# A change to a kernel

A Trainium2 kernel in raw Bass. Each change is traced through the code before it is run; then its result is given, and at the end why.

## The inputs

From the reference program:

~~~python
D_MODEL = 1024
BATCH = 1
SEQ = 512
DEPTH = 2
N_MIXERS = 4
DN_ALPHA = (2.0 * DEPTH) ** 0.25
DN_BETA = (8.0 * DEPTH) ** -0.25
LN_EPS = 1e-5
GDN_HEADS = 8
GDN_DK = D_MODEL // GDN_HEADS
GDN_DV = D_MODEL // GDN_HEADS
GDN_CONV = 4
GDN_CHUNK = 64
RET_HEADS = 4
RET_DK = D_MODEL // RET_HEADS
RET_DV = 2 * D_MODEL // RET_HEADS
RET_CHUNK = 128
RET_ROPE_BASE = 10000.0
GMLP_CHUNK = 128
GMLP_WIDTH = 2 * D_MODEL
GMLP_GROUPS = 8
SB_HEADS = 16
SB_DH = D_MODEL // SB_HEADS
SB_BLOCK = 128
FFN_HIDDEN = ((8 * D_MODEL // 3 + 255) // 256) * 256
FFN_CONV = 3
F32 = jnp.float32
DEPTH_2 = 1
HG_HEADS = 4
HG_HD = 128
HG_WIDTH = HG_HEADS * HG_HD
HG_CHUNK = 64
NSA_HEADS = 8
NSA_KV_HEADS = 2
NSA_HD = 64
NSA_GROUP = NSA_HEADS // NSA_KV_HEADS
NSA_WIDTH = NSA_HEADS * NSA_HD
NSA_KV_WIDTH = NSA_KV_HEADS * NSA_HD
N_BRANCH = 3
CMP_BLOCK = 32
CMP_STRIDE = 16
CMP_HIDDEN = 256
SLC_BLOCK = 64
SLC_TOPK = 16
SLC_Q_CHUNK = 64
WIN = 512
WIN_Q_BLOCK = 128
ROPE_DIM = NSA_HD // 4
def setup_inputs(seed=0):
    out = dict(first_inputs(seed))
    for name, value in second_inputs(seed + 1).items():
        if name != "x":
            out[name + "_2"] = value
    return out
def setup_inputs(seed=0):
    import zlib
    import numpy as np
    out = dict(_drawn_inputs(seed))
    spreads = {}
    factors = {'cond_b': 8.0,
     'ada_b': 4.429,
     'ffn_conv_b': 8.0,
     'gdn_norm_w': 8.0,
     'norm1_g_2': 6.833,
     'hg_norm_g_2': 22.073,
     'q_norm_g_2': 93.804,
     'k_norm_g_2': 30.593,
     'pe_cmp_2': 200.0,
     'norm2_g_2': 20.198,
     'conv_b_2': 20.775}
    for name, (base, spread) in spreads.items():
        noise = np.random.default_rng([zlib.crc32(name.encode()), seed]).standard_normal(out[name].shape)
        drawn = base * np.exp(spread * noise) if base else spread * noise
        out[name] = __import__('jax').numpy.asarray(drawn.astype(out[name].dtype))
    for name, factor in factors.items():
        out[name] = (out[name] * factor).astype(out[name].dtype)
    return out
~~~

## The kernel

This version passes the check below. Parts that the changes do not touch are left out, as marked.

~~~python
from contextlib import ExitStack
import numpy as np
import concourse.bass as bass
from concourse import mybir
ACT = mybir.ActivationFunctionType
ALU = mybir.AluOpType
F32 = mybir.dt.float32
I32 = mybir.dt.int32
AX = mybir.AxisListType.X
P = 128
D = 1024
T = 512
KC = D // P
NT = T // P
# ... lines 15 to 23 left out
NH, NG, ND = 8, 2, 64
CB, CS = 32, 16
SUB = 4
NCMP = (T - CB) // CS + 1
# ... lines 28 to 35 left out
        self.n, self.plan, self.engine = 0, plan, engine
    def tick(self, *name):
        self.n += 1
        if name:
            self.plan[(self.engine, *name)] = self.n
        return 1
# ... lines 42 to 74 left out
def program(nc, dr, out, plan):
    loads = load_order()
    load_at = {key: n for n, key in enumerate(loads)}
    with ExitStack() as ctx:
        def sb(name, shape, dt=F32):
# ... lines 80 to 82 left out
        B = [ctx.enter_context(nc.psum_tensor(f"bank{i}", [P, 512], F32)) for i in range(8)]
        B4 = [b[:, :].rearrange("p (i c) -> p i c", c=P) for b in B]
        pe_done, act_done, dve_done, pool_done = (sem(n) for n in ("pe_done", "act_done", "dve_done", "pool_done"))
# ... lines 86 to 100 left out
        PE, AC, DV, PO = (Steps(plan, e) for e in ("pe", "act", "dve", "pool"))
        DONE = {"pe": pe_done, "act": act_done, "dve": dve_done, "pool": pool_done}
        def at(*name):
            return plan.get(name, 1)
        ring = sb("ring", [P, SLOTS, SLOT])
        XT = sb("XT", [P, KC, T])
        HT = sb("HT", [P, KC, T])
        arena = sb("arena", [P, 26000])
        ident = sb("ident", [P, P])
# ... lines 110 to 114 left out
        mod = sb("mod", [P, 3, 48])
# ... lines 116 to 124 left out
        small = sb("small", [P, 64])
        rqk = sb("rqk", [P, 16])
        comb_v = sb("comb_v", [P, 4, KC])
        def region(offset, *shape):
            size = int(np.prod(shape))
            v = arena[:, offset:offset + size]
            if len(shape) == 2:
                v = v.rearrange("p (a b) -> p a b", b=shape[1])
            if len(shape) == 3:
                v = v.rearrange("p (a b c) -> p a b c", b=shape[1], c=shape[2])
            return v
# ... lines 136 to 139 left out
        def begin(eng, me, stage):
            n = stages.index(stage) if stage in stages else (stages.append(stage) or len(stages) - 1)
            if n and eng is not None:
                for other, steps in (("pe", PE), ("act", AC), ("dve", DV), ("pool", PO)):
                    v = plan.get((other, "end", stages[n - 1]), 0)
                    if v:
                        eng.wait_ge(DONE[other], v)
# ... lines 147 to 192 left out
            nc.vector.tensor_scalar(mod1[:, i, c:c + 16], mod[:, i, c:c + 16], 1.0, None, ALU.add).then_inc(dve_done, DV.tick("mod", i, c + 16))
# ... lines 194 to 204 left out
        before, bias1 = small[:, 56:64], small[:, 48:56]
# ... lines 206 to 244 left out
        def act_first(act):
# ... lines 246 to 251 left out
            wide = before.rearrange("p (k o) -> p k o", o=1).to_broadcast([P, KC, 32])
# ... lines 253 to 326 left out
        GDN_BANK = {4: 0, 5: 1, 0: 4, 1: 5, 2: 6, 6: 0, 3: 4, 7: 1}
        AHEAD_OUT = 4
        def out_weights(pe, tag, n, k):
            v = slot_of(pe, (tag, k // 4))
            c = (k % 4) * D + n * P
            return v[:, c:c + P]
# ... lines 333 to 336 left out
        def gdn_ahead(pe, s0, s1):
            for s in range(s0, s1):
# ... lines 339 to 354 left out
                if k == 6 and n < AHEAD_OUT:
                    ins.then_inc(pe_done, PE.tick("gdn_out", "ahead", n))
        def dve_ahead(dve, tag, i, n, bank):
            g = mod1 if i < 2 else mod
            dve.wait_ge(pe_done, at("pe", tag, "ahead", n))
            dve.wait_ge(pool_done, at("pool", "gdn", "scaled", KC - 1))
            nc.vector.scalar_tensor_tensor(out=XT[:, n, :], in0=B[bank][:, :], scalar=g[:, i, 16 + n:17 + n], in1=XT[:, n, :],
                                           op0=ALU.mult, op1=ALU.add).then_inc(dve_done, DV.tick(tag, "ahead", n))
        def pe_gdn_out(pe):
# ... lines 364 to 368 left out
            for m, n in enumerate(OUT_ORDER):
                bank = GDN_BANK[n]
                if n in (4, 5):
                    ins = out_steps(pe, tag, n, bank, src, 7, 8, False, True)
                elif n < AHEAD_OUT:
                    if n == 3:
                        pe.wait_ge(dve_done, at("dve", tag, "res", 0))
                    ins = out_steps(pe, tag, n, bank, src, 7, 8, True, True)
                else:
                    pe.wait_ge(dve_done, at("dve", tag, "res", n - 2))
                    ins = out_steps(pe, tag, n, bank, src, 0, 8, True, True)
                ins.then_inc(pe_done, PE.tick(tag, "proj", n))
            used((tag, 0))
            used((tag, 1))
            pe_sums(pe, tag, OUT_ORDER[-1], True)
# ... lines 384 to 401 stand in the diff
            nc.tensor.matmul(B[3][:, cols], ones[:, 1, :], sq_sum[:, cols], start=True, stop=False)
            pe.wait_ge(act_done, at("act", tag, "square", c, KC - 1))
            nc.tensor.matmul(B[3][:, cols], ones[:, 1, :], squares[(KC - 1) % 2][:, cols], start=False, stop=True)\
# ... lines 405 to 408 left out
        def act_mix_out(act):
            tag, norm, keep = "mix_out", "norm5", up_hooks(act, 2)
            begin(act, "act", tag)
            def square(c, n):
                cols = HALVES[c]
                act.wait_ge(dve_done, at("dve", tag, "res", c, n))
                if n >= 2:
                    act.wait_ge(dve_done, at("dve", tag, "sq_sum", c, max(n - 2, 1)))
                nc.scalar.activation(squares[n % 2][:, cols], XT[:, n, cols], ACT.Square).then_inc(act_done, AC.tick(tag, "square", c, n))
            def root(c):
                cols = HALVES[c]
# ... lines 420 to 444 left out
            for n in range(1, KC):
                shifted(1, n)
# ... lines 447 to 461 stand in the diff
                    dve.wait_ge(act_done, at("act", tag, "square", c, n))
                    if n > 1:
# ... lines 464 to 466 left out
            def normed(c, n):
                cols = HALVES[c]
                if n == 0:
                    dve.wait_ge(act_done, at("act", norm, "rstd", c))
# ... lines 471 to 477 stand in the diff
                    second()
# ... lines 479 to 485 stand in the diff
            DV.mark("end", tag)
            begin(None, None, norm)
# ... lines 488 to 492 left out
        def pe_sums(pe, tag, last_chunk, has_mean, has_squares=True):
# ... lines 494 to 499 left out
            if has_mean:
                pe.wait_ge(dve_done, at("dve", tag, "res", last_chunk))
                nc.tensor.matmul(B[2][:, :], ones[:, 1, :], XT[:, last_chunk, :], start=False, stop=True)
# ... lines 503 to 507 left out
        def act_residual(act, tag, order):
            begin(act, "act", tag)
            for m, n in enumerate(order):
                act.wait_ge(dve_done, at("dve", tag, "res", n))
# ... lines 512 to 526 left out
        HALVES = (slice(0, TH), slice(TH, T))
# ... lines 528 to 604 left out
        def pe_down(pe, i, has_mean, has_squares=True):
# ... lines 606 to 614 left out
            for p in range(KC // 2):
# ... lines 616 to 626 left out
                def m4():
# ... lines 628 to 820 left out
        def dve_layer_norm(dve, tag, stats, which, i, sc, sh, scaled):
# ... lines 822 to 831 left out
            parts = [(0, n, n + 1) for n in range(4)] + [(0, 4, 6), (0, 6, 8)] + [(1, n, n + 2) for n in range(0, KC, 2)]
            def wide(v, part):
# ... lines 834 to 908 left out
        def pool_layer_norm(pool, tag, after="modulated"):
# ... lines 910 to 979 left out
        def dve_up(dve, i):
# ... lines 981 to 1014 left out
            def ada(j, half):
                first_blocks = {1: (0, 0, 2), 2: (0, 2, 5), 3: (0, 5, 8), 7: (1, 0, 4), 8: (1, 4, 8)}
                step = 2 * j + half - 1
# ... lines 1018 to 1106 left out
            nc.vector.tensor_scalar(mod1[:, i, c0:c1], mod[:, i, c0:c1], 1.0, None, ALU.add).then_inc(dve_done, DV.tick("mod", i, c1))
# ... lines 1108 to 1201 left out
        def pe_gdn(pe):
# ... lines 1203 to 1279 left out
            for h in range(GH):
# ... lines 1281 to 1290 left out
                def ahead(n0, n1):
                    if h + 2 < GH:
                        pe_steps(pe, h + 2, GDN_AHEAD[n0], GDN_AHEAD[n1])
                    elif h + 1 == GH:
                        gdn_ahead(pe, 28 + n0, 28 + n1)
                    elif n0 >= 6:
                        gdn_ahead(pe, 2 * n0 - 12, 2 * n1 - 12)
# ... lines 1298 to 1882 left out
            def scaled(n):
                if n == 0:
                    pool.wait_ge(act_done, at("act", "gdn", "input", 7))
                nc.gpsimd.tensor_scalar(XT[:, n, :], XT[:, n, :], ALPHA, None, ALU.mult).then_inc(pool_done, PO.tick("gdn", "scaled", n))
# ... lines 1887 to 1950 left out
        def pe_out(pe, p, name, fresh=True):
# ... lines 1952 to 1988 left out
            for k in range(8):
                if name == "M2" and p == 0 and k >= 4:
                    pe.wait_ge(dve_done, at("dve", "ret", "out", RH - 1, k - 4))
                last = nc.tensor.matmul(out_, w[:, k, :], x[:, k, :], start=(first and fresh and k == 0), stop=(k == 7),
                                        skip_group_check=not (first and fresh))
# ... lines 1994 to 2148 left out
        def pe_ret(pe):
# ... lines 2150 to 2157 left out
            def product(kind, h, a, name, out_, A, X, cols, first, fresh=True, inputs=None):
                for k in range(4):
# ... lines 2160 to 2162 left out
                    if kind == "v":
                        left, right = X[:, k, cols + a * P:cols + (a + 1) * P], A[:, k, :]
                    else:
                        left, right = A[:, k, :], X[:, k, cols:cols + TH]
# ... lines 2167 to 2236 left out
            for h in range(RH):
                X = 4 - 4 * (h % 2)
# ... lines 2239 to 2265 left out
        def dve_ret(dve):
# ... lines 2267 to 2307 left out
            def rope(h, parts=(0, 2)):
                X = 4 - 4 * (h % 2)
# ... lines 2310 to 2320 left out
            def centred(h):
                X = 4 - 4 * (h % 2)
# ... lines 2323 to 2332 left out
            def scaled(h):
                dve.wait_ge(act_done, at("act", "ret", "std", h))
                for c in range(4):
                    nc.vector.tensor_tensor(OT_r[:, 4 * h + c, :], OT_r[:, 4 * h + c, :], R["rs"], ALU.mult).then_inc(dve_done, DV.tick())
# ... lines 2337 to 2356 left out
            for h in range(RH):
                X = 4 - 4 * (h % 2)
# ... lines 2359 to 2429 left out
        def act_keep_ret(act, name, kind, h, a, before):
# ... lines 2431 to 2433 left out
            src, dst = (ret_places(kind, h, a)[0], ret_m1[a]) if name == "M1" else (ret_places(kind, h, a)[1], ret_m7[a])
# ... lines 2435 to 2438 left out
        def act_ret(act):
# ... lines 2440 to 2456 left out
            for h in range(RH):
                X, Y = 4 - 4 * (h % 2), 4 * (h % 2)
# ... lines 2459 to 2494 left out
        NX = region(o, 8, T); o += 8 * T
        HI = region(o, NT, T); o += NT * T
        VSW = region(o, NT, 280); o += NT * 280
# ... lines 2498 to 2513 left out
        def pe_fill(pe, steps, n):
            for step in range(steps[0], n):
                c, k = step // KC, step % KC
                kind, x = UNITS[c]
                bank = B[6 + c % 2]
# ... lines 2519 to 2538 left out
        def act_units(act, units_out, n):
            for c in range(units_out[0], n):
                kind, x = UNITS[c]
                bank = B[6 + c % 2]
# ... lines 2543 to 2550 left out
                else:
                    dst = HI[:, x, :] if kind == "i" else NX[:, x + 4 * (kind == "c"), :]
# ... lines 2553 to 2599 left out
        def dve_mix_front(dve):
            def step(ins):
                ins.then_inc(dve_done, DV.tick())
                dve.wait_ge(dve_done, DV.n)
# ... lines 2604 to 2795 left out
        def act_hg(act):
# ... lines 2797 to 2799 left out
            def exp(h, t):
                d = HD[t % 3]
                act.wait_ge(dve_done, at("dve", "hg", "diff", h, t))
                nc.scalar.activation(d, d, ACT.Exp).then_inc(act_done, AC.tick("hg", "exp", h, t))
# ... lines 2804 to 2806 left out
            for h in range(HH):
# ... lines 2808 to 2814 left out
                nc.scalar.activation(small[:, 16:20], BH[:, h, P - 1::P], ACT.Exp).then_inc(act_done, AC.tick())
                act.wait_ge(pe_done, at("pe", "hg", "task", h, NTASK - 1))
                act.wait_ge(dve_done, at("dve", "hg", "acc", h, LAST_LEVEL))
                nc.scalar.activation(hgb["KD"], B[3][:, :], ACT.Copy).then_inc(act_done, AC.tick("hg", "kd", h))
# ... lines 2819 to 2826 left out
                if h + 1 < HH:
                    exp(h + 1, 2)
# ... lines 2829 to 2836 left out
            nc.scalar.activation(VSW[:, :, 256:280], VSW[:, :, 256:280], ACT.Sigmoid).then_inc(act_done, AC.tick())
# ... lines 2838 to 2840 left out
        tan = region(work + 4 * T, T)
        XP = region(0, 2, CB, 2 * NCMP)
# ... lines 2843 to 2848 stand in the diff
        PTn = [region(o + m * 2 * T, 2, T) for m in range(2)]; o += 4 * T
        tri = region(o, T); o += T
        KCMP = region(o, 32); o += 32
        VCMP = region(o, 2, ND); o += 2 * ND
        assert o <= 26000
        SB = ((0, 1), (6, 7))
# ... lines 2855 to 2861 stand in the diff
        def half(g):
            return slice(ND * g, ND * g + ND)
        def pe_nsa(pe):
            def ahead(n, k0=0, k1=4):
                if n >= 2 and k0 == 0:
                    pe.wait_ge(dve_done, at("dve", "mix_out", "ahead", n - 2))
                ins = out_steps(pe, "mix_out", n, MIX_BANK[n], lambda c: GH_[:, c, :], k0, k1, k0 == 0, k1 == 4)
                if k1 == 4:
                    ins.then_inc(pe_done, PE.tick("mix_out", "ahead", n))
                    if n == KC - 1:
                        used(("mix_out", 0))
# ... lines 2873 to 2875 left out
            ahead(0, 0, 3)
            ahead(1, 0, 3)
# ... lines 2878 to 2880 left out
                nc.tensor.matmul(B[n % 2][:, :], headsum[:, :], sqn[n % 2], start=True, stop=True).then_inc(pe_done, PE.tick("nsa", "ss", n))
            def compress(s0, s1):
                for s in range(s0, min(s1, 2 * CB)):
                    kv, l = 1 - s // CB, s % CB
                    if l == 0:
                        pe.wait_ge(dve_done, at("dve", "nsa", "blocks", kv))
                        pe.wait_ge(pool_done, at("pool", "nsa", "zeros"))
                    w = slot_of(pe, ("cmp", kv, l // 16)).rearrange("p (l n) -> p l n", n=256)
                    last = nc.tensor.matmul(B[4 + kv][CMP_ROWS[l % 2], 0:256], XP[:, kv, l, :], w[:, l % 16, :], start=(l < 2), stop=(l >= CB - 2))
                    if l % 16 == 15:
                        last.then_inc(pe_done, PE.tick("nsa", "cmp1", kv, l // 16))
                        used(("cmp", kv, l // 16))
            ss(0)
            ahead(0, 3, 4)
            ahead(1, 3, 4)
            def rotate(n):
                pe.wait_ge(dve_done, at("dve", "nsa", "normed", n))
                nc.tensor.matmul(B[2 + n % 2][:, :], rot[:, :], NX[:, NORMED[n], :], start=True, stop=True).then_inc(pe_done, PE.tick("nsa", "rot", n))
# ... lines 2899 to 2909 stand in the diff
                    pe.wait_ge(dve_done, at("dve", "mix_out", "ahead", KC - 2))
                for hc in range(2):
                    for m in range(2):
                        last = nc.tensor.matmul(B[6][:, (2 * kv + hc) * 2 * NCMP:(2 * kv + hc + 1) * 2 * NCMP],
# ... lines 2914 to 2967 stand in the diff
                        pe.wait_ge(dve_done, at("dve", "nsa", "rotated", LAST))
# ... lines 2969 to 2983 stand in the diff
            act_root_tables()
            for n, c in enumerate(NORMED):
                if n >= 2:
                    act.wait_ge(pe_done, at("pe", "nsa", "ss", n - 2))
                nc.scalar.activation(sqn[n % 2], NX[:, c, :], ACT.Square).then_inc(act_done, AC.tick("nsa", "sq", n))
# ... lines 2989 to 2991 left out
                act_rsqrt(act, rsn[n % 2], B[n % 2][:, :], 5).then_inc(act_done, AC.tick("nsa", "std", n))
            for kv in (1, 0):
                act.wait_ge(pe_done, at("pe", "nsa", "cmp1", kv, 1))
                for m, rows_ in enumerate(CMP_ROWS):
                    ins = nc.scalar.activation(SIL[CMP_ROWS[0], 2 * kv + m, :], B[4 + kv][rows_, 0:256], ACT.Copy)
# ... lines 2997 to 3035 stand in the diff
            def step(ins):
                ins.then_inc(dve_done, DV.tick())
                dve.wait_ge(dve_done, DV.n)
            def blocks_of(kv):
                for g in range(NG):
                    for a in range(2):
                        tok = NX[half(g), 4 + kv, a * CS:a * CS + NCMP * CS].rearrange("p (n l) -> p l n", l=CS)
                        dst = XP[half(g), kv, a * CS:(a + 1) * CS, g * NCMP:(g + 1) * NCMP]
                        pos = pecmp[half(g), kv, a * CS:(a + 1) * CS].rearrange("p (l o) -> p l o", o=1).to_broadcast([ND, CS, NCMP])
                        ins = nc.vector.tensor_tensor(dst, tok, pos, ALU.add)
                ins.then_inc(dve_done, DV.tick("nsa", "blocks", kv))
            blocks_of(1)
            nc.vector.memset(tri[:, 0:3 * P], 0.0).then_inc(dve_done, DV.tick())
# ... lines 3049 to 3077 stand in the diff
                nc.vector.scalar_tensor_tensor(out=NX[:, c, :], in0=NX[:, c, :], scalar=gvec[:, 8 + GAIN[c]:9 + GAIN[c]], in1=rsn[n % 2],
                                               op0=ALU.mult, op1=ALU.mult).then_inc(dve_done, DV.tick("nsa", "normed", n))
            def rotated(n):
# ... lines 3081 to 3083 left out
                step(nc.vector.tensor_tensor(NX[:, c, :], NX[:, c, :], COSF, ALU.mult))
                nc.vector.tensor_tensor(NX[:, c, :], NX[:, c, :], tan, ALU.add).then_inc(dve_done, DV.tick("nsa", "rotated", n))
                dve.wait_ge(dve_done, DV.n)
            for n in range(len(NORMED) - 1):
                normed(n)
                rotated(n)
                if n == 0:
                    blocks_of(0)
# ... lines 3092 to 3127 stand in the diff
            for g in range(NG):
                other = (1 - g) * NCMP
# ... lines 3130 to 3140 stand in the diff
        w2c = sb("w2c", [P, 2, 2, ND])
        pecmp = sb("pecmp", [P, 2, CB])
        cmask = sb("cmask", [P, NT, 32])
# ... lines 3144 to 3299 left out
def tables():
# ... lines 3301 to 3317 left out
    last = np.arange(NCMP) * CS + CB - 1
    cm = np.zeros((P, NT, 32), f)
# ... lines 3320 to 3342 left out
def layout(x):
    f = np.float32
    t = tables()
    A = {}
# ... lines 3347 to 3359 left out
    for half in range(2):
# ... lines 3361 to 3408 left out
    nsa = w[512:].reshape(NG, 4, ND, D).transpose(1, 0, 2, 3).reshape(512, D)
    W["mix_out"] = np.stack([rows(w[:512]), rows(nsa)])
    return A, W
def kernel(**inputs):
    import concourse.bacc as bacc
    from concourse.bass_utils import run_bass_kernel_spmd
    A, W = layout({k: np.asarray(v) for k, v in inputs.items()})
# ... lines 3416 to 3429 left out
~~~

## The check

Each version is built for the chip and then run in the instruction-level simulator with its race detector on. The run must end, and the outputs must be finite and agree with the reference within bounds. A version can fail by a data race, a semaphore race, a deadlock, NaN or inf, wrong values, a read of memory that it has not written, or a refusal by the build. The simulator fills memory that was never written with NaN and refuses most reads of bytes that still belong to an earlier tile.

## Change 1, to the kernel above

~~~diff
--- before.py
+++ after.py
@@ -384,18 +384,28 @@
             pe_keep_clock(pe, 13)
         def pe_mix_out(pe):
             tag = "mix_out"
-            begin(pe, "pe", tag)
-            for c, cols in enumerate(HALVES):
+            begin(None, None, tag)
+            for c in range(2):
                 for n in range(KC):
-                    if n >= 2:
-                        pe.wait_ge(dve_done, at("dve", tag, "res", c, n - 2))
-                    bank = B[6 * c + n % 2]
-                    for k in range(4, KC):
-                        last = nc.tensor.matmul(bank[:, cols], out_weights(pe, tag, n, k), HT[:, k, cols], start=(k == 4), stop=(k == KC - 1))
-                    last.then_inc(pe_done, PE.tick(tag, "proj", c, n))
+                    if c or n >= 2:
+                        pe_mix_proj(pe, c, n)
                     if c == 1 and n == 1:
                         pe_mix_sums(pe, 0)
             used((tag, 1))
+        def pe_mix_proj(pe, c, n):
+            tag, cols = "mix_out", HALVES[c]
+            if n == 0:
+                if c == 0:
+                    pe.wait_ge(act_done, at("act", "nsa", "left"))
+                else:
+                    pe.wait_ge(act_done, at("act", "nsa", "o", 3))
+                    pe.wait_ge(dve_done, at("dve", "nsa", "o", 3))
+            if n >= 2:
+                pe.wait_ge(dve_done, at("dve", tag, "res", c, n - 2))
+            bank = B[6 * c + n % 2]
+            for k in range(4, KC):
+                last = nc.tensor.matmul(bank[:, cols], out_weights(pe, tag, n, k), HT[:, k, cols], start=(k == 4), stop=(k == KC - 1))
+            last.then_inc(pe_done, PE.tick(tag, "proj", c, n))
         def pe_mix_sums(pe, c):
             tag, cols = "mix_out", HALVES[c]
             pe.wait_ge(dve_done, at("dve", tag, "sq_sum", c, KC - 2))
@@ -447,15 +457,15 @@
             keep[(1, 5)]()
             keep[(1, 7)]()
             AC.mark("end", norm)
+        def dve_mix_residual(dve, c, n):
+            tag, cols = "mix_out", HALVES[c]
+            dve.wait_ge(pe_done, at("pe", tag, "proj", c, n))
+            nc.vector.scalar_tensor_tensor(out=XT[:, n, cols], in0=B[6 * c + n % 2][:, cols], scalar=mod[:, 2, 16 + n:17 + n], in1=XT[:, n, cols],
+                                           op0=ALU.mult, op1=ALU.add).then_inc(dve_done, DV.tick(tag, "res", c, n))
         def dve_mix_out(dve):
             tag, norm = "mix_out", "norm5"
             begin(dve, "dve", tag)
             first, second = dve_weights(dve, 2, 0)
-            def residual(c, n):
-                cols = HALVES[c]
-                dve.wait_ge(pe_done, at("pe", tag, "proj", c, n))
-                nc.vector.scalar_tensor_tensor(out=XT[:, n, cols], in0=B[6 * c + n % 2][:, cols], scalar=mod[:, 2, 16 + n:17 + n], in1=XT[:, n, cols],
-                                               op0=ALU.mult, op1=ALU.add).then_inc(dve_done, DV.tick(tag, "res", c, n))
             def add_square(c, n):
                 if 0 < n < KC - 1:
                     cols = HALVES[c]
@@ -471,7 +481,8 @@
                 nc.vector.scalar_tensor_tensor(out=HT[:, n, cols], in0=XT[:, n, cols], scalar=comb_v[:, 0, n:n + 1], in1=rstd[:, cols],
                                                op0=ALU.mult, op1=ALU.mult).then_inc(dve_done, DV.tick(norm, "normed", c, n))
             for n in range(KC):
-                residual(0, n)
+                if n >= 2:
+                    dve_mix_residual(dve, 0, n)
                 if n == 4:
                     first()
                 if n == 6:
@@ -479,7 +490,7 @@
                 add_square(0, n)
             dve_combine(dve, 5, 2, 32, 24, None)
             for n in range(KC):
-                residual(1, n)
+                dve_mix_residual(dve, 1, n)
                 if n >= 3:
                     normed(0, n - 3)
                 add_square(1, n)
@@ -2843,6 +2854,7 @@
         o = 4 * CB * NCMP
         SIL = region(o, 4, 256); o += 1024
         HID = region(o, 4, 2 * NCMP); o += 8 * NCMP
+        PTC = region(o, 2, T); o += 2 * T
         assert o <= 4 * HH * T
         o = work
         Pn = [region(o + m * 2 * T, 2 * NT, P) for m in range(3)]; o += 6 * T
@@ -2855,7 +2867,26 @@
         NORMED = [4, 0, 1, 2, 3, 6, 7]
         GAIN = {0: 0, 1: 0, 2: 0, 3: 0, 4: 1, 6: 2, 7: 3}
         SCALE = ND ** -0.5
-        ITEMS = [(r, b, i) for r in range(4) for b, i in [(0, 0)] + [(b, i) for b in (1, 2) for i in range(NT)]]
+        FULL_1, FULL_2 = ((1, 3, 0),), ((2, 3, 0),)
+        MIXED_1, MIXED, MIXED_2 = ((1, 0, 0), (1, 2, 1)), ((1, 1, 0), (2, 1, 2)), ((2, 0, 0), (2, 2, 1))
+        CMP = ("compressed",)
+        ITEMS = [(0, FULL_1), (0, MIXED_1), (None, CMP), (0, MIXED), (0, MIXED_2), (0, FULL_2)]
+        ITEMS += [(r, parts) for r in range(1, 4) for parts in (MIXED, MIXED_1, MIXED_2, FULL_1, FULL_2)]
+        N_ITEMS = len(ITEMS)
+        FIRST_OF = [min(n for n, item in enumerate(ITEMS) if item[0] == r) for r in range(4)]
+        LAST_OF = [max(n for n, item in enumerate(ITEMS) if item[0] == r) for r in range(4)]
+        LEFT_DONE = N_ITEMS - 3
+        CMP_COLS = 32
+        def cmp_scores(n, g):
+            return B[SB[n % 2][g]][:, :].rearrange("p (a c) -> p a c", c=CMP_COLS)[:, :, 0:NCMP]
+        def cmp_probs(n, g):
+            return Pn[n % 3][:, 4 * g:4 * g + 4, :].rearrange("p j (r c) -> p (j r) c", c=CMP_COLS)[:, :, 0:NCMP]
+        def cmp_rows(r):
+            return slice(CMP_COLS * r, CMP_COLS * r + NCMP)
+        def max_col(n, m, g):
+            return small[:, 32 + 4 * (n % 2) + 2 * m + g:33 + 4 * (n % 2) + 2 * m + g]
+        def sum_col(n, m, g):
+            return small[:, 40 + 4 * (n % 2) + 2 * m + g:41 + 4 * (n % 2) + 2 * m + g]
         MIX_BANK = [6, 7, 6, 7, 6, 7, 6, 3]
         MIX_AHEAD = {0: 2, 1: 3, 2: 4, 3: 5, 4: 6}
         CMP_ROWS = (slice(0, 2 * NCMP), slice(ND, ND + 2 * NCMP))
@@ -2899,11 +2930,13 @@
             LAST = len(NORMED) - 1
             for n in range(LAST):
                 ss(n + 1)
-                compress(12 * n, 12 * n + 6)
                 if n in MIX_AHEAD:
                     ahead(MIX_AHEAD[n])
-                rotate(n)
-                compress(12 * n + 6, 12 * n + 12)
+                    rotate(n)
+                    compress(12 * n, 12 * n + 12)
+                else:
+                    compress(12 * n, 12 * n + 12)
+                    rotate(n)
             for kv in (1, 0):
                 pe.wait_ge(act_done, at("act", "nsa", "halves", kv))
                 if kv:
@@ -2914,54 +2947,24 @@
                                                 SIL[CMP_ROWS[0], 2 * kv + m, hc * P:(hc + 1) * P], ident[CMP_ROWS[0], CMP_ROWS[0]],
                                                 start=(m == 0), stop=(m == 1))
             last.then_inc(pe_done, PE.tick("nsa", "hidT"))
-            pe.wait_ge(dve_done, at("dve", "nsa", "rotated", LAST - 1))
-            ahead(KC - 1, 0, 2)
-            pe.wait_ge(act_done, at("act", "nsa", "hid"))
-            for g in range(NG):
-                blk = slice(g * NCMP, (g + 1) * NCMP)
-                for hc in range(2):
-                    nc.tensor.matmul(B[4][half(g), 0:NCMP], w2c[:, 0, hc, :], HID[:, hc, blk], start=(hc == 0), stop=(hc == 1))
-                for hc in range(2):
-                    last = nc.tensor.matmul(B[5][0:NCMP, g * ND:(g + 1) * ND], HID[:, 2 + hc, blk], w2c[:, 1, hc, :],
-                                            start=(hc == 0), stop=(hc == 1))
-            last.then_inc(pe_done, PE.tick("nsa", "cmp2"))
-            rotate(LAST)
             def scores(n):
-                r, b, i = ITEMS[n]
-                if n == 0:
-                    pe.wait_ge(act_done, at("act", "nsa", "cmp2"))
+                r, parts = ITEMS[n]
                 if n >= 2:
                     pe.wait_ge(act_done, at("act", "nsa", "exp", n - 2, 1))
-                if b == 0:
+                if parts == CMP:
+                    pe.wait_ge(act_done, at("act", "nsa", "cmp2"))
                     for i in range(NT):
+                        for r in range(4):
+                            for g in range(NG):
+                                last = nc.tensor.matmul(cmp_scores(n, g)[:, 4 * i + r, :], NX[half(g), r, i * P:(i + 1) * P], KCMP[half(g), 0:NCMP],
+                                                        start=True, stop=True)
+                else:
+                    for b, i, o in parts:
                         for g in range(NG):
-                            last = nc.tensor.matmul(B4[SB[n % 2][g]][:, i, 0:NCMP], NX[half(g), r, i * P:(i + 1) * P], KCMP[half(g), 0:NCMP],
-                                                    start=True, stop=True)
-                else:
-                    for g in range(NG):
-                        last = nc.tensor.matmul(B[SB[n % 2][g]][:, 0:(i + 1) * P], NX[half(g), r, i * P:(i + 1) * P],
-                                                NX[half(g), 5 + b, 0:(i + 1) * P], start=True, stop=True)
+                            last = nc.tensor.matmul(B[SB[n % 2][g]][:, o * P:(o + i + 1) * P], NX[half(g), r, i * P:(i + 1) * P],
+                                                    NX[half(g), 5 + b, 0:(i + 1) * P], start=True, stop=True)
                 last.then_inc(pe_done, PE.tick("nsa", "score", n))
-            def values(n):
-                r, b, i = ITEMS[n]
-                pe.wait_ge(act_done, at("act", "nsa", "pt", n, 1))
-                if b == 0:
-                    if r:
-                        pe.wait_ge(dve_done, at("dve", "nsa", "o", r - 1))
-                    for g in range(NG):
-                        last = nc.tensor.matmul(B[4 + g][half(g), :], VCMP[0:NCMP, g, :], PTn[n % 2][0:NCMP, g, :], start=True, stop=True)
-                else:
-                    for j in range(i + 1):
-                        for g in range(NG):
-                            last = nc.tensor.matmul(B[4 + g][half(g), i * P:(i + 1) * P], VSW[:, j, (b - 1) * P + g * ND:(b - 1) * P + (g + 1) * ND],
-                                                    PTn[n % 2][:, g, j * P:(j + 1) * P], start=False, stop=True, skip_group_check=True)
-                last.then_inc(pe_done, PE.tick("nsa", "pv", n))
-            scores(0)
-            scores(1)
-            ahead(KC - 1, 2, 4)
-            for n, (r, b, i) in enumerate(ITEMS):
-                if n + 2 < len(ITEMS):
-                    scores(n + 2)
+            def turned(n):
                 for g in range(NG):
                     pe.wait_ge(dve_done, at("dve", "nsa", "p", n, g))
                     if n == 0:
@@ -2969,15 +2972,60 @@
                         pe.wait_ge(dve_done, at("dve", "mix_out", "ahead", KC - 1))
                     if n:
                         pe.wait_ge(act_done, at("act", "nsa", "pt", n - 1, g))
-                    for j in range(NT if b == 0 else i + 1):
-                        if b == 0:
-                            last = nc.tensor.transpose(B4[2 + g][0:NCMP, j, :], Pn[n % 3][:, 4 * g + j, 0:NCMP], ident[:, :])
-                        else:
-                            last = nc.tensor.transpose(B4[2 + g][:, j, :], Pn[n % 3][:, 4 * g + j, :], ident[:, :])
+                    for j in range(NT):
+                        last = nc.tensor.transpose(B4[2 + g][:, j, :], Pn[n % 3][:, 4 * g + j, :], ident[:, :])
                     last.then_inc(pe_done, PE.tick("nsa", "pt", n, g))
+            def compressed_values(r, first):
+                for g in range(NG):
+                    last = nc.tensor.matmul(B[4 + g][half(g), :], VCMP[cmp_rows(r), g, :], PTC[cmp_rows(r), g, :], start=first, stop=True,
+                                            skip_group_check=not first)
+                return last
+            def values(n):
+                r, parts = ITEMS[n]
+                pe.wait_ge(act_done, at("act", "nsa", "pt", n, 1))
+                if parts == CMP:
+                    compressed_values(0, False).then_inc(pe_done, PE.tick("nsa", "pv", n))
+                    return
+                if n == LEFT_DONE + 1:
+                    pe.wait_ge(act_done, at("act", "nsa", "left"))
+                if r and n == FIRST_OF[r]:
+                    pe.wait_ge(dve_done, at("dve", "nsa", "o", r - 1))
+                    pe.wait_ge(act_done, at("act", "nsa", "o", r - 1))
+                    compressed_values(r, True)
+                for m, (b, i, o) in enumerate(parts):
+                    for j in range(i + 1):
+                        for g in range(NG):
+                            first = n == 0 and m == 0 and j == 0
+                            last = nc.tensor.matmul(B[4 + g][half(g), i * P:(i + 1) * P], VSW[:, j, (b - 1) * P + g * ND:(b - 1) * P + (g + 1) * ND],
+                                                    PTn[n % 2][:, g, (o + j) * P:(o + j + 1) * P], start=first, stop=True, skip_group_check=not first)
+                last.then_inc(pe_done, PE.tick("nsa", "pv", n))
+            pe.wait_ge(act_done, at("act", "nsa", "std", LAST))
+            pe.wait_ge(dve_done, at("dve", "nsa", "rotated", LAST - 1))
+            scores(0)
+            rotate(LAST)
+            pe.wait_ge(act_done, at("act", "nsa", "hid"))
+            for g in range(NG):
+                blk = slice(g * NCMP, (g + 1) * NCMP)
+                for hc in range(2):
+                    nc.tensor.matmul(B[4][half(g), 0:NCMP], w2c[:, 0, hc, :], HID[:, hc, blk], start=(hc == 0), stop=(hc == 1))
+                for r in range(4):
+                    for hc in range(2):
+                        last = nc.tensor.matmul(B[5][cmp_rows(r), g * ND:(g + 1) * ND], HID[:, 2 + hc, blk], w2c[:, 1, hc, :],
+                                                start=(hc == 0), stop=(hc == 1))
+            last.then_inc(pe_done, PE.tick("nsa", "cmp2"))
+            scores(1)
+            ahead(KC - 1)
+            for n in range(N_ITEMS):
+                if n + 2 < N_ITEMS:
+                    if n == 1:
+                        pe.wait_ge(dve_done, at("dve", "nsa", "rotated", LAST))
+                    scores(n + 2)
+                turned(n)
                 if n:
                     values(n - 1)
-            values(len(ITEMS) - 1)
+            pe_mix_proj(pe, 0, 0)
+            pe_mix_proj(pe, 0, 1)
+            values(N_ITEMS - 1)
             PE.mark("end", "nsa")
         def act_nsa(act):
             begin(act, "act", "nsa")
@@ -2997,39 +3045,47 @@
                 ins.then_inc(act_done, AC.tick("nsa", "halves", kv))
             act.wait_ge(pe_done, at("pe", "nsa", "hidT"))
             nc.scalar.activation(HID[:, :, :], B[6][:, 0:8 * NCMP].rearrange("p (a n) -> p a n", a=4), ACT.Silu).then_inc(act_done, AC.tick("nsa", "hid"))
+            def exp(n):
+                r, parts = ITEMS[n]
+                if n >= 3:
+                    act.wait_ge(pe_done, at("pe", "nsa", "pt", n - 3, 1))
+                if parts == CMP:
+                    for g in range(NG):
+                        act.wait_ge(dve_done, at("dve", "nsa", "max", n, g))
+                        nc.scalar.activation(cmp_probs(n, g), cmp_scores(n, g), ACT.Exp, scale=SCALE).then_inc(act_done, AC.tick("nsa", "exp", n, g))
+                else:
+                    for g in range(NG):
+                        for m, (b, i, o) in enumerate(parts):
+                            act.wait_ge(dve_done, at("dve", "nsa", "max", n, g, m))
+                            nc.scalar.activation(Pn[n % 3][:, 4 * g + o:4 * g + o + i + 1, :].rearrange("p j c -> p (j c)"),
+                                                 B[SB[n % 2][g]][:, o * P:(o + i + 1) * P], ACT.Exp, scale=-1.0, bias=max_col(n, m, g),
+                                                 accum_out=sum_col(n, m, g)).then_inc(act_done, AC.tick("nsa", "exp", n, g))
+            def copied(g, r, cols):
+                return nc.scalar.activation(HT[half(g), 4 + r, cols], B[4 + g][half(g), cols], ACT.Copy)
+            exp(0)
             act.wait_ge(pe_done, at("pe", "nsa", "cmp2"))
             nc.scalar.activation(KCMP[:, 0:NCMP], B[4][:, 0:NCMP], ACT.Copy).then_inc(act_done, AC.tick())
-            nc.scalar.activation(VCMP[0:NCMP, :, :], B[5][0:NCMP, 0:2 * ND].rearrange("p (g d) -> p g d", g=2), ACT.Copy)\
-                .then_inc(act_done, AC.tick("nsa", "cmp2"))
-            def exp(n):
-                r, b, i = ITEMS[n]
-                if n >= 3:
-                    act.wait_ge(pe_done, at("pe", "nsa", "pt", n - 3, 1))
-                if b == 0:
-                    for g in range(NG):
-                        act.wait_ge(dve_done, at("dve", "nsa", "max", n, g))
-                        nc.scalar.activation(Pn[n % 3][:, 4 * g:4 * g + 4, 0:NCMP], B4[SB[n % 2][g]][:, :, 0:NCMP], ACT.Exp, scale=SCALE)\
-                            .then_inc(act_done, AC.tick("nsa", "exp", n, g))
-                else:
-                    for g in range(NG):
-                        act.wait_ge(dve_done, at("dve", "nsa", "max", n, g))
-                        c = 2 * (n % 2) + g
-                        nc.scalar.activation(Pn[n % 3][:, 4 * g:4 * g + i + 1, :].rearrange("p j c -> p (j c)"), B[SB[n % 2][g]][:, 0:(i + 1) * P],
-                                             ACT.Exp, scale=-1.0, bias=small[:, 20 + c:21 + c], accum_out=small[:, 40 + c:41 + c])\
-                            .then_inc(act_done, AC.tick("nsa", "exp", n, g))
-            exp(0)
-            for n, (r, b, i) in enumerate(ITEMS):
-                if n + 1 < len(ITEMS):
+            for r in range(4):
+                last = nc.scalar.activation(VCMP[cmp_rows(r), :, :], B[5][cmp_rows(r), 0:2 * ND].rearrange("p (g d) -> p g d", g=2), ACT.Copy)
+            last.then_inc(act_done, AC.tick("nsa", "cmp2"))
+            for n, (r, parts) in enumerate(ITEMS):
+                if n + 1 < N_ITEMS:
                     exp(n + 1)
+                if r and n == FIRST_OF[r] + 1:
+                    act.wait_ge(pe_done, at("pe", "nsa", "pv", LAST_OF[r - 1]))
+                    copied(1, r - 1, slice(0, T)).then_inc(act_done, AC.tick("nsa", "o", r - 1))
+                if n == N_ITEMS - 1:
+                    act.wait_ge(pe_done, at("pe", "nsa", "pv", LEFT_DONE))
+                    copied(0, 3, HALVES[0])
+                    copied(1, 3, HALVES[0]).then_inc(act_done, AC.tick("nsa", "left"))
                 if n >= 2:
                     act.wait_ge(pe_done, at("pe", "nsa", "pv", n - 2))
                 for g in range(NG):
                     act.wait_ge(pe_done, at("pe", "nsa", "pt", n, g))
-                    if b == 0:
-                        ins = nc.scalar.activation(PTn[n % 2][0:NCMP, g, :], B[2 + g][0:NCMP, :], ACT.Copy)
-                    else:
-                        ins = nc.scalar.activation(PTn[n % 2][:, g, 0:(i + 1) * P], B[2 + g][:, 0:(i + 1) * P], ACT.Copy)
-                    ins.then_inc(act_done, AC.tick("nsa", "pt", n, g))
+                    dst = PTC[:, g, :] if parts == CMP else PTn[n % 2][:, g, :]
+                    nc.scalar.activation(dst, B[2 + g][:, :], ACT.Copy).then_inc(act_done, AC.tick("nsa", "pt", n, g))
+            act.wait_ge(pe_done, at("pe", "nsa", "pv", N_ITEMS - 1))
+            copied(1, 3, HALVES[1]).then_inc(act_done, AC.tick("nsa", "o", 3))
             AC.mark("end", "nsa")
         def dve_nsa(dve):
             begin(dve, "dve", "nsa")
@@ -3049,29 +3105,59 @@
             nc.vector.tensor_copy(tri[:, 3 * P:4 * P], causal[:, 2, :]).then_inc(dve_done, DV.tick())
             dve_ahead(dve, "mix_out", 2, 0, MIX_BANK[0])
             dve_ahead(dve, "mix_out", 2, 1, MIX_BANK[1])
-            cm = cmask[:, :, 0:NCMP]
-            valid = cmask[:, :, 31:32].rearrange("p i o -> p (i o)")
+            cm = cmask[:, :, 0:NCMP].rearrange("p (i o) c -> p i o c", o=1).to_broadcast([P, NT, 4, NCMP])
+            valid = cmask[:, :, 31:32].to_broadcast([P, NT, 4])
             def front(n):
-                r, b, i = ITEMS[n]
+                r, parts = ITEMS[n]
                 dve.wait_ge(pe_done, at("pe", "nsa", "score", n))
-                if b == 0:
-                    S = [B4[SB[n % 2][g]][:, :, 0:NCMP] for g in range(NG)]
-                    m4 = [small[:, 24 + 4 * g:28 + 4 * g] for g in range(NG)]
+                if parts == CMP:
+                    m16 = [small[:, 16 * g:16 * g + 16] for g in range(NG)]
                     for g in range(NG):
-                        ins = nc.vector.tensor_tensor(S[g], S[g], cm, ALU.add)
+                        S = B[SB[n % 2][g]][:, :].rearrange("p (i r c) -> p i r c", r=4, c=CMP_COLS)[:, :, :, 0:NCMP]
+                        ins = nc.vector.tensor_tensor(S, S, cm, ALU.add)
                     step(ins)
                     for g in range(NG):
-                        ins = nc.vector.reduce_max(m4[g], S[g], AX)
+                        ins = nc.vector.reduce_max(m16[g], cmp_scores(n, g), AX)
                     step(ins)
                     for g in range(NG):
-                        nc.vector.tensor_tensor(S[g], S[g], m4[g].rearrange("p (i o) -> p i o", o=1).to_broadcast([P, NT, NCMP]), ALU.subtract)\
-                            .then_inc(dve_done, DV.tick("nsa", "max", n, g))
+                        wide = m16[g].rearrange("p (a o) -> p a o", o=1).to_broadcast([P, 16, NCMP])
+                        nc.vector.tensor_tensor(cmp_scores(n, g), cmp_scores(n, g), wide, ALU.subtract).then_inc(dve_done, DV.tick("nsa", "max", n, g))
                 else:
                     for g in range(NG):
-                        S, c = B[SB[n % 2][g]], 2 * (n % 2) + g
-                        nc.vector.tensor_tensor_reduce(out=S[:, 0:(i + 1) * P], in0=S[:, 0:(i + 1) * P], in1=tri[:, (3 - i) * P:4 * P],
-                                                       scale=-SCALE, scalar=3e38, op0=ALU.add, op1=ALU.min,
-                                                       accum_out=small[:, 20 + c:21 + c]).then_inc(dve_done, DV.tick("nsa", "max", n, g))
+                        for m, (b, i, o) in enumerate(parts):
+                            S = B[SB[n % 2][g]][:, o * P:(o + i + 1) * P]
+                            nc.vector.tensor_tensor_reduce(out=S, in0=S, in1=tri[:, (3 - i) * P:4 * P], scale=-SCALE, scalar=3e38, op0=ALU.add,
+                                                           op1=ALU.min, accum_out=max_col(n, m, g)).then_inc(dve_done, DV.tick("nsa", "max", n, g, m))
+            def scaled(n):
+                r, parts = ITEMS[n]
+                if parts == CMP:
+                    s32 = small[:, 0:32]
+                    dve.wait_ge(act_done, at("act", "nsa", "exp", n, 1))
+                    for g in range(NG):
+                        ins = nc.vector.reduce_sum(small[:, 16 * g:16 * g + 16], cmp_probs(n, g), AX)
+                    step(ins)
+                    step(nc.vector.reciprocal(s32, s32))
+                    s16 = [small[:, 16 * g:16 * g + 16].rearrange("p (i r) -> p i r", r=4) for g in range(NG)]
+                    for g in range(NG):
+                        ins = nc.vector.tensor_tensor(s16[g], s16[g], valid, ALU.mult)
+                    step(ins)
+                    for g in range(NG):
+                        gates = VSW[:, :, 256 + 12 * g:268 + 12 * g].rearrange("p i (r b) -> p i r b", b=3)[:, :, :, 0]
+                        ins = nc.vector.tensor_tensor(s16[g], s16[g], gates, ALU.mult)
+                    step(ins)
+                    for g in range(NG):
+                        wide = small[:, 16 * g:16 * g + 16].rearrange("p (a o) -> p a o", o=1).to_broadcast([P, 16, NCMP])
+                        nc.vector.tensor_tensor(cmp_probs(n, g), cmp_probs(n, g), wide, ALU.mult).then_inc(dve_done, DV.tick("nsa", "p", n, g))
+                else:
+                    dve.wait_ge(act_done, at("act", "nsa", "exp", n, 1))
+                    c = 40 + 4 * (n % 2)
+                    step(nc.vector.reciprocal(small[:, c:c + 2 * len(parts)], small[:, c:c + 2 * len(parts)]))
+                    for g in range(NG):
+                        head = NG * 2 * g + r
+                        for m, (b, i, o) in enumerate(parts):
+                            p = Pn[n % 3][:, 4 * g + o:4 * g + o + i + 1, :].rearrange("p j c -> p (j c)")
+                            nc.vector.tensor_scalar(p, p, sum_col(n, m, g), VSW[:, i, 256 + 3 * head + b:257 + 3 * head + b],
+                                                    ALU.mult, ALU.mult).then_inc(dve_done, DV.tick("nsa", "p", n, g))
             def normed(n):
                 c = NORMED[n]
                 dve.wait_ge(act_done, at("act", "nsa", "std", n))
@@ -3092,36 +3178,24 @@
                 if n in MIX_AHEAD:
                     dve_ahead(dve, "mix_out", 2, MIX_AHEAD[n], MIX_BANK[MIX_AHEAD[n]])
             normed(len(NORMED) - 1)
+            front(0)
             rotated(len(NORMED) - 1)
-            front(0)
-            dve_ahead(dve, "mix_out", 2, KC - 1, MIX_BANK[KC - 1])
-            for n, (r, b, i) in enumerate(ITEMS):
-                if n + 1 < len(ITEMS):
-                    front(n + 1)
-                dve.wait_ge(act_done, at("act", "nsa", "exp", n, 1))
-                if b == 0:
-                    Pc = Pn[n % 3][:, :, 0:NCMP]
-                    s8 = small[:, 32:40]
-                    step(nc.vector.reduce_sum(s8, Pc, AX))
-                    step(nc.vector.reciprocal(s8, s8))
-                    for g in range(NG):
-                        s4 = s8[:, 4 * g:4 * g + 4]
-                        step(nc.vector.tensor_tensor(s4, s4, valid, ALU.mult))
-                        step(nc.vector.tensor_tensor(s4, s4, VSW[:, :, 256 + 3 * (NG * 2 * g + r)], ALU.mult))
-                        w4 = s4.rearrange("p (i o) -> p i o", o=1).to_broadcast([P, NT, NCMP])
-                        nc.vector.tensor_tensor(Pc[:, 4 * g:4 * g + 4, :], Pc[:, 4 * g:4 * g + 4, :], w4, ALU.mult)\
-                            .then_inc(dve_done, DV.tick("nsa", "p", n, g))
+            for n, (r, parts) in enumerate(ITEMS):
+                if n == 0:
+                    scaled(0)
+                    front(1)
+                    dve_ahead(dve, "mix_out", 2, KC - 1, MIX_BANK[KC - 1])
                 else:
-                    c = 40 + 2 * (n % 2)
-                    step(nc.vector.reciprocal(small[:, c:c + 2], small[:, c:c + 2]))
-                    for g in range(NG):
-                        head = NG * 2 * g + r
-                        p = Pn[n % 3][:, 4 * g:4 * g + i + 1, :].rearrange("p j c -> p (j c)")
-                        nc.vector.tensor_scalar(p, p, small[:, c + g:c + g + 1], VSW[:, i, 256 + 3 * head + b:257 + 3 * head + b],
-                                                ALU.mult, ALU.mult).then_inc(dve_done, DV.tick("nsa", "p", n, g))
-                if b == 1 and i == 0 and r:
-                    dve_o(dve, r - 1)
-            dve_o(dve, 3)
+                    if n + 1 < N_ITEMS:
+                        front(n + 1)
+                    scaled(n)
+                if r and n == FIRST_OF[r] + 1:
+                    dve.wait_ge(pe_done, at("pe", "nsa", "pv", LAST_OF[r - 1]))
+                    nc.vector.tensor_copy(HT[half(0), 3 + r, :], B[4][half(0), :]).then_inc(dve_done, DV.tick("nsa", "o", r - 1))
+            dve_mix_residual(dve, 0, 0)
+            dve_mix_residual(dve, 0, 1)
+            dve.wait_ge(pe_done, at("pe", "nsa", "pv", N_ITEMS - 1))
+            nc.vector.tensor_copy(HT[half(0), 7, HALVES[1]], B[4][half(0), HALVES[1]]).then_inc(dve_done, DV.tick("nsa", "o", 3))
             DV.mark("end", "nsa")
         def pool_nsa(pool):
             begin(pool, "pool", "nsa")
@@ -3130,11 +3204,6 @@
                 ins = nc.gpsimd.memset(XP[half(g), :, :, other:other + NCMP], 0.0)
             ins.then_inc(pool_done, PO.tick("nsa", "zeros"))
             PO.mark("end", "nsa")
-        def dve_o(dve, r):
-            last_item = max(n for n, item in enumerate(ITEMS) if item[0] == r)
-            dve.wait_ge(pe_done, at("pe", "nsa", "pv", last_item))
-            nc.vector.tensor_copy(HT[half(0), 4 + r, :], B[4][half(0), :])
-            nc.vector.tensor_copy(HT[half(1), 4 + r, :], B[5][half(1), :]).then_inc(dve_done, DV.tick("nsa", "o", r))
         comb = sb("comb", [P, P + 8])
         headsum = sb("headsum", [P, P])
         rot = sb("rot", [P, P])
~~~

### Trace

1. Hunks in order.
- `pe_mix_out`: stage wait dropped; projections move to `pe_mix_proj` (banks 0, 1, 6, 7; HT chunks 4..7).
- `dve_mix_residual`: hoisted; (0,0) and (0,1) move into `dve_nsa`.
- Regions and names: PTC; 21 ITEMS; `small` 0..47 as maxima and sums.
- PE nsa: compress/rotate reordered; compressed scores as one item; VCMP replicated at partitions 0, 32, 64, 96; every transpose takes four blocks.
- ACT nsa: `exp`, `copied`, "left", "o". DVE nsa: `front`, `scaled`, output copies. `dve_o` removed.

2. Item geometry. FULL has i=3, o=0: blocks 0..3. MIXED_1 and MIXED_2 fill block 0 and blocks 1..3. MIXED fills 0..1 and 2..3. All four Pn blocks are written per g, so the transpose over `range(NT)` reads fresh data. Each r gets i=0,1,2,3 for both b=1 and b=2: the first six items have FULL_1, MIXED_1, MIXED, MIXED_2, FULL_2, and later r have the same five. No pair is missed or doubled.

3. Does PTC fit? XP takes 4*32*31 = 3968, SIL ends at 4992, HID at 5240, PTC at 6264, against 4*4*512 = 8192. It overlaps none of these.

4. Compressed layout. Score column group is 4i+r. `cmp_probs` puts it at block i, columns 32r..32r+30. Its transpose gives rows 32r+c, columns i*128+token, matching `PTC[cmp_rows(r), g, :]` and `VCMP[cmp_rows(r), g, :]`. Gates 256+12g+3r equal the old 256+3(4g+r). `valid` repeats over r. The mask operand has three free dims, one with step 0; only S is in PSUM, so the one-PSUM-input rule holds.

5. Are columns 31, 63, 95, 127 of Pn[2] unwritten when transposed? Item 2 is its first user, and exp skips them. The first T floats are `tan`, at work+4T, written by DVE. The next T belong to arena bytes whose earlier writers are left out. A transpose keeps each input column in its own output row, so only rows 31, 63, 95, 127 of PTC are affected, and no `cmp_rows` slice includes them. Values cannot go wrong here; a NaN along the way would need arena bytes that no earlier stage touched, which the printed lines do not settle.

6. Start-up on PE. `scores(0)` writes banks 0 and 1, last used by `ss(6)` and `ss(5)`; the wait on std LAST covers both readers. It needs NX[0] and NX[6], rotated at n=1 and n=5; the wait on rotated LAST-1 covers them. `scores(1)` writes banks 6 and 7 after "hid" and after mix ahead 5 and 6 were read. `scores(2)` needs NX[0..3] and KCMP: act "cmp2" covers it. `scores(3)` first reads NX[7] and waits for rotated LAST. `rotate(6)` reuses bank 2 after normed 6, which follows rotated 4 on DVE. Bank 3 for `ahead(7)` was read by rotated 5, already waited for.

7. Could start-up deadlock? DVE: normed(6), front(0), rotated(6), scaled(0), front(1), ahead 7. PE: score 0, rotate 6, cmp2, score 1, ahead 7, score 2, turned(0). ACT: hid, exp(0), cmp2 copies, exp(1), pt(0). front(0) needs only score 0; rotated(6) needs rot 6, which PE issues on normed 6; scaled(0) needs exp(0), before the cmp2 copies. turned(0) waits for p(0), rotated LAST and ahead 7, and DVE reaches all three without turned(0). No cycle.

8. exp(0) overlaps rotated(6). Pn[0] is work..work+2T, `tan` starts at work+4T, so they are disjoint. The sqn/rsn placement is left out, but max(0) follows normed(6), the last rsn reader, and std(6) follows the last sqn read.

9. PSUM bits. At item 0, `first` is true for m=0, j=0 on both g: it clears each bank over the 64 partitions written, and writes columns 384..511. Item 1 overwrites columns for i=0 and i=2. Item 2 adds onto those and overwrites i=1, whose bits are clear. Item 3 adds at i=1. The Trainium skill's PSUM page describes exactly this add-or-overwrite rule. For r>=1 `compressed_values(r, True)` starts all 512 columns. The KCMP/VCMP reads precede pt(0,1), which values(0) awaits.

10. Middle trip, r=0 to 1: FIRST_OF[1] = 6, LAST_OF[0] = 5. PE trip 6 runs values(5). DVE trip 7 does front(8), scaled(7), waits pv 5, copies. ACT trip 7 does exp(8), waits pv 5, copies. PE trip 7 does scores(9) on exp(7), turned(7) on p(7) and pt(6), then values(6), which waits for both "o" 0 values. Each predecessor is reachable; both bank readers are awaited.

11. Slots. exp(n) waits pt(n-3,1) for Pn. PTn waits pv(n-2). Max columns 32+4(n%2) are rewritten by front(n+2), after score n+2, after exp(n,1). Sum columns are rewritten by exp(n+2), after max(n+2), issued after scaled(n). Repeated ticks of one name keep the last count, so p(n,g) means all parts. Columns 0..31 of `small` are used only by item 2 here.

12. Tail. LEFT_DONE = 18, a MIXED_2; items 19 and 20 touch only columns 384..511. ACT at trip 20 waits pv 18, copies both left halves, ticks "left". values(19) waits for it, so no PE write meets these reads. proj(0,0) and (0,1) write banks 0 and 1, which item 20 used; turned(20) waited for p(20), after exp(20). HT chunks 4..6 were awaited at FIRST_OF[3] and earlier; chunk 7 left is "left". DVE residuals wait only for proj 0,0 and 0,1, issued before values(20), so no cycle.

13. Do the dropped stage waits matter? proj(1,0) waits for ACT "o" 3 and DVE "o" 3, the last right-half copies. `pe_mix_sums(0)`, which uses bank 3, follows them, hence follows pt(20). Banks 6 and 7 were released by exp(19). Projections with n>=2 wait for "res" n-2. Every needed order is retained.

14. Operand legality. `B[5][cmp_rows(3)]` starts at partition 96 with 31 rows, as do the K=31 operands of `compressed_values(3)`. The Trainium skill's TensorE page allows tile positions 0/32/64/96, and 31 fits in one strip. g=0 and g=1 go to different banks with the same row tile. A builder assertion stricter than this at 96 cannot be excluded from the printed lines.

15. Weighing. No certain fault was found. The riskiest new access is the early projection over the left half of HT chunk 7 while banks 4 and 5 are still accumulating; `pe.wait_ge(act_done, at("act", "nsa", "left"))` in `values` and in `pe_mix_proj` closes it. Residual doubt lies with base partition 96, stale arena columns and unseen users of `small`. The forecast is a pass.

Verdict before the run: it passes the check (chance of passing: 77 in 100).

### Result

The version failed with a data race.

~~~text
PsumBankConflict: PSUM bank conflict (core 0): Activation READ(bank6) and the earlier DVE WRITE(bank6) both use PSUM bank 6, partitions 0-31, and nothing orders them: the earlier instruction is DVE instruction #2343 and engine Activation is only synchronized with DVE instructions through #2342.
Prior Instruction I-17542 : DVE TENSOR_TENSOR_REDUCE_ADD_MIN out=[dt.float32@bank6_set+128:[[512, 128], [1, 384]], dt.float32@small_set+38:[[64, 128], [1, 1]]] in=[dt.float32@bank6_set+128:[[512, 128], [1, 384]], dt.float32@arena_set+21728:[[26000, 128], [1, 384]], 300000000000000000000000000000000000000, -0.125] isa_opcode=174 verify=True op_name=TENSOR_TENSOR_REDUCE_ADD_MIN rd1_en=True subdim=0 shape=CustomDveShape.TTSS imm2=0.0 row=1 perf_max=0 stateful=False 
Current Instruction I-11915 : ACT Activation wait:S[dve_done]>=2251 out=[dt.float32@arena_set+17504:[[26000, 128], [1, 128]], dt.float32@small_set+44:[[64, 128], [1, 1]]] in=[dt.float32@bank6_set:[[512, 128], [1, 128]], dt.float32@small_set+36:[[64, 128], [1, 1]], -1, 0] func=ActivationFunctionType.Exp  update:S[act_done]++1
~~~

## Trying a fix

The message sets an Activation read of bank 6 columns 0..127 against a DVE write of columns 128..511. In ACT's `exp`, the reader uses `small` columns 36 and 44: odd item, g=0, part m=0. In `front`, the writer puts its result in column 38, which is m=1 of the same item and g. With i=0 then i=2 this is a MIXED_1 or MIXED_2 item. The change's line `act.wait_ge(dve_done, at("dve", "nsa", "max", n, g, m))` releases the first exponential after part 0's maximum, while DVE's next instruction still rewrites part 1 in that bank. The Trainium skill's PSUM page counts disjoint columns of one bank and quadrant as a collision. A repair must hold every read of a bank until its last part's maximum. Waiting once per g in `exp` covers all mixed items on banks 0, 1, 6 and 7; the compressed branch already waits for its last write of each bank.

~~~diff
--- before.py
+++ after.py
@@ -3056,6 +3056,6 @@
                 else:
                     for g in range(NG):
+                        act.wait_ge(dve_done, at("dve", "nsa", "max", n, g, len(parts) - 1))
                         for m, (b, i, o) in enumerate(parts):
-                            act.wait_ge(dve_done, at("dve", "nsa", "max", n, g, m))
                             nc.scalar.activation(Pn[n % 3][:, 4 * g + o:4 * g + o + i + 1, :].rearrange("p j c -> p (j c)"),
                                                  B[SB[n % 2][g]][:, o * P:(o + i + 1) * P], ACT.Exp, scale=-1.0, bias=max_col(n, m, g),
~~~

With the last part's count awaited, no DVE write of the bank remains when either exponential reads it; g=0 and g=1 use different banks. `front` issues all maxima of an item without waiting for its exponentials, so no cycle arises, and every awaited tick exists, m=0 for single-part items included. No count or space changes. The remaining risk is a second fault further on: stale columns of Pn[2], the partition-96 operands, or an unseen user of `small`. A pass is likelier than not. Chance of passing: 80 in 100.

The patched version passed the check.

The pass confirms the order between the two engines inside an item; the patched version was not run on a chip. The patch cures the fault: the wait now covers DVE's last write of the bank. It gives up the overlap of part 0's exponential with part 1's maximum on one bank, and keeps the rest of the change. The forecast's "must" was too strong: the bank rule asks only for an order, and making DVE wait for part 0's exponential before it writes part 1 would also give one.

## Why change 1 failed

The deciding rule comes from the message and the Trainium skill's PSUM page: accesses by two engines need an order per bank and 32-partition quadrant, even at disjoint columns. Before the change each window item had one DVE write per bank, and its tick was the one that `exp` awaited, so no second write could remain.

On a chip the skill page reports a collision error and wrong reads when such accesses overlap, while a write that collides only with a read landed intact; no chip run was made.

The trace in hindsight. Step 11 stopped short. It says "Max columns 32+4(n%2) are rewritten by front(n+2), after score n+2, after exp(n,1)", which is true, but it checked reuse between items only. Accesses inside one item, part 1 on DVE against part 0 on ACT, were visited by no step. Step 11 even states "Repeated ticks of one name keep the last count, so p(n,g) means all parts", but did not notice that the "max" names carry m and so release part by part.

Step 2 had already listed MIXED items with two parts. Both parts index `B[SB[n % 2][g]]`, and the trace never applied the bank rule to DVE against ACT here. Step 15's choice of riskiest access was also wrong.

To carry over. When a change packs several independently signalled pieces into one PSUM bank, check that each access by one engine is ordered, before or after, with each access by another engine to the same bank and 32-partition quadrant, even where the columns are disjoint. A wait for one piece orders nothing against the pieces that the first engine accesses later.
